# A change to a kernel

A Trainium2 kernel in raw Bass. Each change is traced through the code before it is run; then its result is given, and at the end why.

## The inputs

From the reference program:

~~~python
D_MODEL = 1024
BATCH = 1
SEQ = 256
DEPTH = 2
CONV_WIDTH = D_MODEL // 2
CONV_GROUPS = 8
CONV_K = 3
HEAD_DIM = 64
ATT_WIDTH = D_MODEL - CONV_WIDTH
ATT_HEADS = ATT_WIDTH // HEAD_DIM
IN_WIDTH = 3 * CONV_WIDTH + 3 * ATT_WIDTH
MOBA_BLOCK = 256
MOBA_TOPK = 3
QUERY_CHUNK = 32
ROPE_THETA = 10000.0
N_GROUPS = 4
EXPERTS_PER_GROUP = 4
N_EXPERTS = N_GROUPS * EXPERTS_PER_GROUP
TOP_K_IN_GROUP = 2
D_FF_EXPERT = D_MODEL // 4
EPS = 1e-6
NEG = -1e30
kernel_name = "hymba_conv_moba_hmoe_adaln"
_drawn_inputs = setup_inputs
def setup_inputs(seed: int = 0) -> dict:
    key = jax.random.key(seed)
    ks = jax.random.split(key, 24)
    f32 = jnp.float32
    D, L = D_MODEL, DEPTH
    def nrm(k, shape, s):
        return jax.random.normal(k, shape, f32) * s
    x = jax.random.normal(ks[0], (BATCH, SEQ, D), f32)
    c = jax.random.normal(ks[1], (BATCH, D), f32)
    offset = jax.random.randint(ks[2], (BATCH, 1), 0, 4096, dtype=jnp.int32)
    positions = offset + jnp.arange(SEQ, dtype=jnp.int32)[None, :]
    return {
        "x": x,
        "c": c,
        "positions": positions,
        "norm1_g": 1.0 + nrm(ks[3], (L, D), 0.02),
        "norm2_g": 1.0 + nrm(ks[4], (L, D), 0.02),
        "w_ada": nrm(ks[5], (L, D, 6 * D), 0.5 * D ** -0.5),
        "b_ada": nrm(ks[6], (L, 6 * D), 0.02),
        "w_in": nrm(ks[7], (L, D, IN_WIDTH), D ** -0.5),
        "conv_w": nrm(ks[8], (L, CONV_K, CONV_WIDTH), CONV_K ** -0.5),
        "q_norm_g": 1.0 + nrm(ks[9], (L, HEAD_DIM), 0.02),
        "k_norm_g": 1.0 + nrm(ks[10], (L, HEAD_DIM), 0.02),
        "conv_out_g": 1.0 + nrm(ks[11], (L, CONV_WIDTH), 0.02),
        "attn_out_g": 1.0 + nrm(ks[12], (L, ATT_WIDTH), 0.02),
        "w_out": nrm(ks[13], (L, D, D), D ** -0.5),
        "w_router_group": nrm(ks[14], (L, D, N_GROUPS), D ** -0.5),
        "b_router_group": nrm(ks[15], (L, N_GROUPS), 0.01),
        "w_router_expert": nrm(ks[16], (L, D, N_EXPERTS), D ** -0.5),
        "b_router_expert": nrm(ks[17], (L, N_EXPERTS), 0.01),
        "w_gate": nrm(ks[18], (L, N_EXPERTS, D, D_FF_EXPERT), D ** -0.5),
        "w_up": nrm(ks[19], (L, N_EXPERTS, D, D_FF_EXPERT), D ** -0.5),
        "w_down": nrm(ks[20], (L, N_EXPERTS, D_FF_EXPERT, D), D_FF_EXPERT ** -0.5),
    }
def setup_inputs(seed=0):
    import zlib
    import numpy as np
    out = dict(_drawn_inputs(seed))
    spreads = {}
    factors = {'norm1_g': 4.453,
     'norm2_g': 4.272,
     'q_norm_g': 8.0,
     'k_norm_g': 8.0,
     'conv_out_g': 6.026,
     'attn_out_g': 6.671,
     'b_router_group': 6.695,
     'b_router_expert': 8.0}
    for name, (base, spread) in spreads.items():
        noise = np.random.default_rng([zlib.crc32(name.encode()), seed]).standard_normal(out[name].shape)
        drawn = base * np.exp(spread * noise) if base else spread * noise
        out[name] = __import__('jax').numpy.asarray(drawn.astype(out[name].dtype))
    for name, factor in factors.items():
        out[name] = (out[name] * factor).astype(out[name].dtype)
    return out
~~~

## The kernel

This version passes the check below. Parts that the changes do not touch are left out, as marked.

~~~python
from contextlib import ExitStack
import concourse.bass as bass
import numpy as np
from concourse import mybir
ALU = mybir.AluOpType
ACT = mybir.ActivationFunctionType
AX = mybir.AxisListType
F32 = mybir.dt.float32
F32R = mybir.dt.float32r
I32 = mybir.dt.int32
P = 128
EPS = 1e-6
# ... lines 13 to 20 left out
RING = 6
RAW = 10
# ... lines 23 to 25 left out
def trunk(nc, x, c, positions, norm1_g, norm2_g, w_ada, b_ada, w_in, conv_w, q_norm_g, k_norm_g,
          conv_out_g, attn_out_g, w_out, w_rg, b_rg, w_re, b_re, w_gate, w_up, w_down, out):
    _, S, D = x.shape
    L = norm1_g.shape[0]
# ... lines 30 to 33 left out
    NE, _, F = w_gate.shape[1:]
# ... lines 35 to 37 left out
    T = S // P
    KD = D // P
# ... lines 40 to 43 left out
    NP = NE // 2
# ... lines 45 to 48 left out
    win_v = w_in.rearrange("l (k p) n -> l p k n", p=P)
# ... lines 50 to 55 left out
    with ExitStack() as ctx:
        def sb(name, shape, dt=F32):
            return ctx.enter_context(nc.sbuf_tensor(name, shape, dt))
        def sem(name):
            return ctx.enter_context(nc.semaphore(name))
        ps = ctx.enter_context(nc.psum_tensor("ps", [P, 8, 512], F32))
        raw = sb("raw", [P, RAW, 2048])
        whi = sb("whi", [P, RING, 1024], F32R)
        wlo = sb("wlo", [P, RING, 1024], F32R)
# ... lines 65 to 67 left out
        act_hi = sb("act_hi", [P, KD, S], F32R)
        act_lo = sb("act_lo", [P, KD, S], F32R)
        tokmaj = sb("tokmaj", [P, T, D])
# ... lines 71 to 80 left out
        ident = sb("ident", [P, P])
        ones = sb("ones", [P, P])
# ... lines 83 to 102 left out
        before = sb("before", [P, P])
# ... lines 104 to 108 left out
        logit4 = wflat[:, 2368:2368 + S]
# ... lines 110 to 122 left out
        xn_hi = act_hi[:, :, :].rearrange("p k s -> p (k s)").rearrange("p (t d) -> p t d", t=T)
        xn_lo = act_lo[:, :, :].rearrange("p k s -> p (k s)").rearrange("p (t d) -> p t d", t=T)
        hg = (qkT[:, :, :, :].rearrange("p w c s -> p (w c) s"),
              cbc[:, :, :, :].rearrange("p a c s -> p (a c) s"))
# ... lines 127 to 133 stand in the diff
        hidT = wflat[:, 1024:1536].rearrange("p (b k s) -> p b k s", b=2, k=2)
        r_land = qkT[:, :, :, :].rearrange("p w c s -> p (w c s)")
# ... lines 136 to 145 left out
        gqk_in = sem("gqk_in")
        rw_ready = sem("rw_ready")
        lines_in = sem("lines_in")
        lines_T = sem("lines_T")
        raw_full = [sem(f"raw_full{r}") for r in range(RAW)]
        gate_bias = sem("gate_bias")
        gate_row_ready = sem("gate_row_ready")
        gate_out = sem("gate_out")
        gate_full = sem("gate_full")
        out_done = sem("out_done")
# ... lines 156 to 165 left out
        mod_ready = sem("mod_ready")
# ... lines 167 to 170 left out
        xn_ready = [sem(f"xn_ready{t}") for t in range(T)]
        xn_upper = sem("xn_upper")
        xT_done = sem("xT_done")
        hf_raw = sem("hf_raw")
# ... lines 175 to 231 left out
        scatter_done = sem("scatter_done")
# ... lines 233 to 249 left out
        chunks = [("A0", 0), ("A1", 0)]
# ... lines 251 to 253 left out
        steps_before = [sum(1 for kind, _ in chunks[:i] if kind != "G") for i in range(len(chunks))]
        chunk_units = [4 if kind in ("A0", "A1") else KD for kind, _ in chunks]
# ... lines 256 to 277 left out
        ring_slot, landed = {}, {}
        counts, pos = [0] * RAW, 0
        for unit in stream:
# ... lines 281 to 287 stand in the diff
        NPAR = 2 + 4 * L
        NLINES = 6
        @block.sync
        def _(sp):
            def load(unit):
                kind, l, i = unit
                r = ring_slot[unit]
                dst = raw[:, r, :]
                if kind == "a":
                    which, layer = chunks[l]
                    row = ada_v[layer, :, i, :]
                    if which in ("A0", "A1"):
                        c0 = 512 * int(which == "A1")
                        for j in range(2):
                            sp.dma_start(dst.rearrange("p (j v n) -> p j v n", j=2, v=2)[:, j, :, :],
                                         ada_v[layer, :, 2 * i + j, 0:2 * D].rearrange("p (v n) -> p v n", v=2)
                                         [:, :, c0:c0 + 512]).then_inc(raw_full[r], 16)
                        return
                    if which == "G":
                        src = row.rearrange("p (g n) -> p g n", g=2)[:, :, 2 * D:3 * D]
                        dst = dst.rearrange("p (g n) -> p g n", g=2)
                    else:
                        src = row[:, 0:2 * D] if which == "A" else row[:, 3 * D:5 * D]
# ... lines 311 to 319 stand in the diff
                                 wout_v[l, s, :, 2 * half:2 * half + 2, :]).then_inc(raw_full[r], 16)
                elif kind == "g":
                    e, h = i
                    parts = dst.rearrange("p (g k f) -> p g k f", g=2, k=4)
                    for g, w in enumerate((gate_v, up_v)):
                        sp.dma_start(parts[:, g, :, :], w[l, e, h]).then_inc(raw_full[r], 16)
                else:
                    sp.dma_start(dst.rearrange("p (k n) -> p k n", k=2), down_v[l, i]
                                 ).then_inc(raw_full[r], 16)
            def wait_free(unit):
                kind, l, i = unit
                if kind == "a":
                    sp.wait_ge(ada_used, units_before[l] + i + 1)
                elif kind == "w":
                    sp.wait_ge(lo_done, HALVES * l + 2 * i + 2)
                elif kind == "g":
                    sp.wait_ge(gu_used, 2 * (NP * l + i[0] // 2) + i[1] + 1)
                else:
                    sp.wait_ge(down_used, 2 * (NP * l + i // 2 + 1))
            def extra_loads(l):
                sp.wait_ge(over_known, l + 1)
                with sp.If(sp.value_load(over_i[0:1, l:l + 1], min_val=0, max_val=1) > 0):
                    sp.wait_ge(gu_used, 2 * NP * (l + 1))
                    for e in range(NE):
                        for part in range(3):
                            sp.wait_ge(x_used, 3 * NE * l + 3 * e + part)
                            if part < 2:
                                dst = stage.rearrange("p (g k f) -> p g k f", g=2, k=4)
                                for g, w in enumerate((gate_v, up_v)):
                                    sp.dma_start(dst[:, g, :, :], w[l, e, part]).then_inc(x_full, 16)
                            else:
                                sp.dma_start(stage.rearrange("p (k n) -> p k n", k=2), down_v[l, e]
                                             ).then_inc(x_full, 16)
                with sp.Else():
                    sp.sem_inc(x_full, X_LOADS)
            sp.dma_start(c_col[:, :], c.rearrange("a (p k) -> (a p) k", k=KD)).then_inc(c_landed, 16)
            holder = [None] * RAW
            for unit in stream:
                if unit[0] == "x":
                    extra_loads(unit[1])
                    continue
                r = ring_slot[unit]
                if holder[r] is not None:
                    wait_free(holder[r])
                holder[r] = unit
                load(unit)
            for t in range(T):
                sp.wait_ge(res_ready, T * (L - 1) + t + 1)
                sp.dma_start(out_v[:, t, :], res[:, t, :]).then_inc(out_done, 16)
            sp.wait_ge(out_done, 16 * T)
        @block.gpsimd
        def _(pool):
# ... lines 372 to 377 left out
            pool.memset(ident[:, :], 0.0).then_inc(pool_step, 1)
# ... lines 379 to 397 left out
            def load(dst, src):
                pool.dma_start(dst, src).then_inc(par_in, 16)
# ... lines 400 to 402 left out
            pool.wait_ge(mod_ready, 2)
# ... lines 404 to 406 left out
            for l in range(L):
                for w, dst in ((w_rg, rg_in), (w_re, re_in)):
                    rows = w[l].rearrange("(h p k) n -> h p (k n)", h=2, k=4)
                    for h in range(2):
                        load(dst[:, l, h, :], rows[h])
# ... lines 412 to 430 left out
        def _(act):
# ... lines 432 to 436 left out
            def lines(dst, src):
                act.dma_start(dst, src).then_inc(lines_in, 16)
# ... lines 439 to 444 left out
            lines(mix_rows[2 * L:5 * L, :], conv_w.rearrange("l r n -> (l r) n"))
            def split_half(l, i):
# ... lines 447 to 457 stand in the diff
                split_half(l, 2 * u)
                split_half(l, 2 * u + 1)
            def ada_out(kind, l):
                q = chunk_of[(kind, l)]
                act.wait_ge(ada_used, units_before[q + 1])
                if q > 0:
                    act.wait_ge(mod_sum, steps_before[q])
                if kind == "M":
                    act.wait_ge(gate_full, 16 * (l + 1))
                act.activation(mod_rows[:, :], ps[:, 6, :], ACT.Copy).then_inc(mod_evac, 1)
# ... lines 468 to 471 left out
            def norm_evac(m, banks):
                act.wait_ge(mod_ready, m + 2 if m > 0 else 1)
                for bank in banks:
                    act.wait_ge(xT_done, 4 * m + bank + 1)
                    for j in (2 * bank, 2 * bank + 1):
                        ins = act.activation(hf[:, j, :], ps[:, bank, (j % 2) * S:(j % 2 + 1) * S],
                                             ACT.Identity, scale=mod_t[:, m % 2, 1, j:j + 1],
                                             bias=mod_t[:, m % 2, 0, j:j + 1])
                    ins.then_inc(hf_act, 1)
# ... lines 481 to 485 left out
                           ACT.Copy).then_inc(crep_ready, 1)
            act.wait_ge(crep_ready, 3)
# ... lines 488 to 508 stand in the diff
                ins.then_inc(hf_act, 1)
            for l in range(L):
                n0 = HALVES * l
                m = 2 * l
                if l > 0:
                    act.activation(stat[:, 62:63], eps_col, ACT.Sqrt)
                    for t in range(T):
                        act.wait_ge(res_ready, T * (l - 1) + t + 1)
                        act.activation(tokmaj[:, t, :], res[:, t, :], ACT.Square, accum_out=stat[:, t:t + 1]
# ... lines 518 to 524 stand in the diff
                    bank = (4, 0)[w]
                    for t in range(T):
                        ins = act.activation(tokmaj[:, t, w * AW:(w + 1) * AW], ps[:, bank + t, :],
# ... lines 528 to 538 left out
                def pT_out(u):
                    act.wait_ge(pT_done, 4 * l + u + 1)
# ... lines 541 to 546 stand in the diff
                qk_out(1)
                split(l, 7)
# ... lines 549 to 552 left out
                act.activation(cb, ps[:, 2:4, :].rearrange("p a (b s) -> p (a b) s", s=S),
                               ACT.Copy).then_inc(proj_evac, 1)
                split(l, 8)
                split(l, 9)
                act.wait_ge(unit_used, n0 + 16)
                act.activation(cc, ps[:, 4:6, :].rearrange("p a (b s) -> p (a b) s", s=S),
                               ACT.Copy).then_inc(proj_evac, 1)
                split(l, 10)
                act.wait_ge(rw_ready, 1)
                for w in range(2):
                    act.wait_ge(qkT_done, 2 * l + w + 1)
                    bank = (0, 2)[w]
                    act.activation(qkT[:, w, :, :],
                                   ps[:, bank:bank + 2, :].rearrange("p a (b s) -> p (a b) s", s=S),
# ... lines 567 to 569 left out
                split(l, 11)
                split_half(l, 24)
                pT_out(0)
                pT_out(1)
                split_half(l, 25)
                exps(2)
                exps(3)
                split(l, 13)
                pT_out(2)
                pT_out(3)
                split_half(l, 28)
# ... lines 581 to 585 left out
                act.activation(cb[:, 0, :], ps[:, 7, S:2 * S], ACT.Sqrt, scale=1.0 / CW,
                               bias=eps_col).then_inc(croot, 1)
                split_half(l, 29)
# ... lines 589 to 591 left out
                ada_out("M", l)
# ... lines 593 to 608 left out
                act.activation(tokmaj[:, 0, :].rearrange("p (h k q) -> p h q k", h=2, k=4),
                               res[:, 0, :].rearrange("p (h q k) -> p h q k", h=2, k=4),
                               ACT.Copy, scale=stat[:, 0:1]).then_inc(xn_ready[0], 1)
                act.wait_ge(xn_ready[0], m + 1)
                act.activation(xn_hi[:, 0, :], tokmaj[:, 0, :], ACT.Copy).then_inc(xhi_ready, 1)
                root(m, 1)
                act.wait_ge(rstd_ready, T * l + 2)
                act.activation(tokmaj[:, 1, 512:D].rearrange("p (k q) -> p q k", k=4),
                               res[:, 1, 512:D].rearrange("p (q k) -> p q k", k=4),
                               ACT.Copy, scale=stat[:, 1:2]).then_inc(xn_upper, 1)
                act.wait_ge(mod_ready, m + 2)
                for pair, bank in ((1, 5), (3, 1)):
                    act.wait_ge(xT_done, 4 * m + pair + 1)
                    for j in (2 * pair, 2 * pair + 1):
                        ins = act.activation(hf[:, j, :], ps[:, bank, (j % 2) * S:(j % 2 + 1) * S],
# ... lines 624 to 626 left out
                act.wait_ge(xn_ready[1], m + 1)
                act.wait_ge(xn_upper, l + 1)
                act.activation(xn_hi[:, 1, :], tokmaj[:, 1, :], ACT.Copy).then_inc(xhi_ready, 1)
                act.wait_ge(rows_done, l + 1)
                act.activation(logit4, ps[:, 4, 0:S], ACT.Copy).then_inc(rows_ready, 1)
                if l + 1 < L:
                    ada_out("A", l + 1)
                def piece_out(q, g):
                    act.wait_ge(gather_done, 4 * (NQ * l + q) + g + 1)
                    bank = g if q == 0 else 1
                    for j in range(2):
                        k = 2 * g + j
                        ins = act.activation(hg[q % 2][:, k, :], ps[:, bank, j * S:(j + 1) * S], ACT.Identity,
# ... lines 640 to 646 left out
                for a in range(4):
                    act.wait_ge(selT_done, 4 * l + a + 1)
                    act.activation(selT[:, 4 * a:4 * a + 4, :],
                                   ps[:, 4 + a, :].rearrange("p (b s) -> p b s", s=P), ACT.Copy
                                   ).then_inc(selT_ready, 1)
                def y_high(p):
                    for n in range(2):
                        act.wait_ge(yg_ready, 2 * (NP * l + p) + n + 1)
# ... lines 655 to 669 stand in the diff
                    act.wait_ge(gu_used, 2 * E + 2)
                    if p >= 2:
# ... lines 672 to 677 left out
                        act.wait_ge(down_used, 2 * (E - 1))
                    act.activation(hidT[:, p % 2, :, :], ps[:, 0, 0:2 * P].rearrange("p (k s) -> p k s", k=2),
# ... lines 680 to 686 stand in the diff
                    for k in range(KD):
                        ins = act.activation(hfx[:, k, :], ps[:, k // 2, (k % 2) * S:(k % 2 + 1) * S],
# ... lines 689 to 702 left out
        def _(dve):
# ... lines 704 to 713 left out
            def split_half(l, i):
                n = HALVES * l + i
                dve.wait_ge(hi_done, n + 1)
                dve.tensor_tensor(wlo[:, slot(n), :],
                                  raw[:, ring_slot[("w", l, i // 2)], (i % 2) * 1024:(i % 2 + 1) * 1024],
                                  whi[:, slot(n), :].bitcast(F32), ALU.subtract).then_inc(lo_done, 1)
            def split(l, u):
                split_half(l, 2 * u)
                split_half(l, 2 * u + 1)
            def square_sum(t, cols, out):
                return dve.tensor_tensor_reduce(out=tokmaj[:, t, cols], in0=res[:, t, cols], in1=res[:, t, cols],
                                                scale=1.0, scalar=0.0, op0=ALU.mult, op1=ALU.add,
                                                accum_out=out)
            def token_scale(m, t):
                dve.wait_ge(rstd_root, T * m + t + 1)
                link(dve.reciprocal(stat[:, t:t + 1], stat[:, 2 + t:3 + t]))
                dst, src = tokmaj[:, t, :], res[:, t, :]
                if m % 2:
                    dst = dst.rearrange("p (h k q) -> p h q k", h=2, k=4)
                    src = src.rearrange("p (h q k) -> p h q k", h=2, k=4)
                dve.tensor_scalar(dst, src, stat[:, t:t + 1], None, ALU.mult).then_inc(xn_ready[t], 1)
# ... lines 735 to 765 left out
            dve.tensor_tensor(r_sum[:, :], ident[:, 0:NR], ident[:, 32:32 + NR], ALU.add).then_inc(rsum_ready, 1)
            for i in (2, 3):
                dve.wait_ge(rsum_ready, i - 1)
                dve.tensor_tensor(r_sum[:, :], r_sum[:, :], ident[:, 32 * i:32 * i + NR], ALU.add
# ... lines 770 to 777 left out
            def first_modulation(a):
# ... lines 779 to 783 left out
                dve.scalar_tensor_tensor(out=mod_t[:, 0, 1, ks], in0=mod_t[:, 0, 1, ks], scalar=1.0,
                                         in1=mod_col[:, 0, ks, 6 * L], op0=ALU.add, op1=ALU.mult
                                         ).then_inc(mod_ready, 1)
            def modulation(kind, l):
                h = 0 if kind == "A" else 1
                step = steps_before[chunk_of[(kind, l)]]
                dve.wait_ge(mod_sum, step + 1)
# ... lines 791 to 794 left out
                dve.wait_ge(mod_read, step + 1)
                dve.scalar_tensor_tensor(out=mod_t[:, h, 1, :], in0=mod_t[:, h, 1, :], scalar=1.0,
                                         in1=mod_col[:, h, :, (6 + h) * L + l], op0=ALU.add, op1=ALU.mult
                                         ).then_inc(mod_ready, 1)
# ... lines 799 to 803 left out
            def activation_parts(l, banks):
                for bank in banks:
                    dve.wait_ge(hf_act, 6 * l + bank + 1)
                    js = slice(2 * bank, 2 * bank + 2)
                    link(dve.tensor_copy(act_hi[:, js, :], hf[:, js, :]))
                    dve.tensor_tensor(act_lo[:, js, :], hf[:, js, :], act_hi[:, js, :].bitcast(F32),
                                      ALU.subtract).then_inc(act_ready, 1)
            first_modulation(0)
# ... lines 812 to 821 stand in the diff
                    for t in range(T):
# ... lines 823 to 829 stand in the diff
                    dve.wait_ge(crep_ready, 4)
                for w in range(2):
                    for s in range(2):
                        for half in range(2):
                            hs = slice(half * HH, half * HH + HH)
                            ins = dve.tensor_tensor(
# ... lines 836 to 841 stand in the diff
                    cols = slice(w * AW, (w + 1) * AW)
                    squares = wflat[:, w * 1024:(w + 1) * 1024]
                    link(dve.tensor_tensor(squares.rearrange("p (t d) -> p t d", t=T), tokmaj[:, :, cols],
                                           tokmaj[:, :, cols], ALU.mult))
# ... lines 846 to 849 left out
                split(l, 6)
                head_squares(1)
                split(l, 7)
                dve.wait_ge(qk_root, l + 1)
                link(dve.reciprocal(stat[:, 4:36], stat[:, 4:36]))
                for t in range(T):
                    qk = tokmaj[:, t, :].rearrange("p (h d) -> p h d", d=HD)
# ... lines 857 to 859 left out
                    for s in range(2):
                        for w in range(2):
                            ins = dve.tensor_tensor(
                                parts[s][:, w * AW:(w + 1) * AW].rearrange("p (h d) -> p h d", d=HD),
                                tokmaj[:, t, w * AW:(w + 1) * AW].rearrange("p (h d) -> p h d", d=HD),
# ... lines 865 to 867 left out
                    q4 = tokmaj[:, t, :].rearrange("p (h a d) -> p h a d", a=2, d=HH)
# ... lines 869 to 872 left out
                    split(l, 8 + t)
                split(l, 10)
# ... lines 875 to 972 left out
                dve.tensor_scalar(tokmaj[:, 1, 0:512].rearrange("p (k q) -> p q k", k=4),
                                  res[:, 1, 0:512].rearrange("p (q k) -> p q k", k=4),
                                  stat[:, 1:2], None, ALU.mult).then_inc(xn_ready[1], 1)
                dve.wait_ge(mod_ready, m + 2)
                for pair, bank in ((0, 4), (2, 0)):
                    dve.wait_ge(xT_done, 4 * m + pair + 1)
# ... lines 979 to 1059 left out
                def y_parts(p):
# ... lines 1061 to 1065 left out
                        dve.tensor_tensor(y_f[:, cols], ps[:, 2 + n, :], gates[:, 1, cols], ALU.mult
                                          ).then_inc(yg_ready, 1)
# ... lines 1068 to 1082 stand in the diff
                                             in0=ps[:, 0, F:2 * F].rearrange("p (q k) -> p q k", k=2),
                                             scalar=cw[:, p:p + 1],
                                             in1=sil[:, p % 2, :].rearrange("p (q k) -> p q k", k=2),
                                             op0=ALU.mult, op1=ALU.mult
# ... lines 1087 to 1093 stand in the diff
                    return dve.tensor_tensor(row, row, ps[:, 4 + 2 * t:6 + 2 * t, :], ALU.add)
                dve.wait_ge(over_known, l + 1)
# ... lines 1096 to 1123 left out
        def _(pe):
            def ada_acc(kind, l, ks):
                q = chunk_of[(kind, l)]
                if ks[0] == 0 and q > 0:
                    pe.wait_ge(mod_evac, steps_before[q])
                    before_q = sum(1 for name, _ in chunks[:q] if name == "G")
                    if before_q:
                        pe.wait_ge(gate_row_ready, before_q)
                for k in ks:
                    unit = ("a", q, k)
                    pe.wait_ge(raw_full[ring_slot[unit]], landed[unit])
                    for i in range(4):
                        row = 2 * k + i // 2 if q < 2 else k
                        ins = pe.matmul(ps[32 * i:32 * i + 32, 6, :], c_rep[:, row, :],
                                        raw[:, ring_slot[unit], i * 512:(i + 1) * 512],
                                        start=(k == 0), stop=(k == chunk_units[q] - 1), skip_group_check=True)
                    ins.then_inc(ada_used, 1)
            def first_cols(a):
                pe.wait_ge(mod_evac, a + 1)
                if a > 0:
                    pe.wait_ge(mod_read, a)
                for j in range(4):
                    ins = pe.matmul(ps[:, 7, 2 * j:2 * j + 2], mod_rows[:, j * P:(j + 1) * P], rowsel2[:, :],
                                    start=True, stop=True)
                ins.then_inc(mod_sum, 1)
            def ada_cols(kind, l):
# ... lines 1150 to 1152 left out
                    pe.wait_ge(mod_read, steps_before[q])
                for j in range(4):
# ... lines 1155 to 1160 stand in the diff
                    for pair, bank in enumerate(banks):
                        if m % 2 and t == T - 1 and pair == 2:
                            pe.wait_ge(xn_upper, m // 2 + 1)
                        for j in (2 * pair, 2 * pair + 1):
                            ins = pe.transpose(ps[:, bank, (j % 2) * S + t * P:(j % 2) * S + (t + 1) * P],
                                               tokmaj[:, t, j * P:(j + 1) * P], ident[:, :])
                        if t == T - 1:
                            ins.then_inc(xT_done, 1)
            acts = (act_hi, act_lo)
            def wait_half(l, i):
# ... lines 1171 to 1179 stand in the diff
            pe.wait_ge(crep_ready, 2)
            ada_acc("A0", 0, range(0, 1))
            pe.wait_ge(lines_in, 16 * NLINES)
            for h in range(2):
                for k in range(KD):
# ... lines 1185 to 1187 left out
                    pe.transpose(ps[:, 4, c0:c0 + 8 * L], rows, ident[0:8 * L, 0:8 * L])
            for j in range(KC):
                c0 = 16 * L * KD + 5 * L * j
# ... lines 1191 to 1212 stand in the diff
                                    ins = pe.matmul(ps[:, bank + j // 2, (j % 2) * S:(j % 2 + 1) * S],
                                                    w[pw][:, kk * 512 + j * P:kk * 512 + (j + 1) * P],
                                                    acts[pa][:, k, :], start=(k == 0 and p == 0 and j % 2 == 0),
                                                    stop=(k == KD - 1 and p == 2), skip_group_check=True)
                        else:
                            for t in range(T):
                                for p, (pa, pw) in enumerate(PASSES):
                                    ins = pe.matmul(ps[:, bank + t, :], acts[pa][:, k, t * P:(t + 1) * P],
                                                    w[pw][:, kk * 512:(kk + 1) * 512],
                                                    start=(k == 0 and p == 0), stop=(k == KD - 1 and p == 2))
                    ins.then_inc(unit_used, 1)
                for u in range(6):
                    i, part = u % 3, u // 3
                    if l == 0 and i == 2 and part == 0:
                        pe.wait_ge(hf_raw, 1)
                    elif i == 2 and part == 0:
                        pe.wait_ge(act_ready, 4 * l + 4)
                    for half in range(2):
                        if i == 0:
                            pe.wait_ge(act_ready, 4 * l + 2 * part + half + 1)
# ... lines 1233 to 1240 stand in the diff
                    for cpair in range(H // 2):
                        for t in range(T):
                            a0 = (cpair % 2) * S + t * P
                            ins = pe.transpose(ps[:, bank + cpair // 2, a0:a0 + P],
                                               tokmaj[:, t, w * AW + cpair * P:w * AW + (cpair + 1) * P],
                                               ident[:, :])
# ... lines 1247 to 1250 left out
                def scores(u):
                    for h, bank, _ in heads(u):
                        rows = slice((h % 2) * HD, (h % 2) * HD + HD)
                        for t in range(T):
                            cols = slice(0, P) if t == 0 else slice(P, 384)
                            ins = pe.matmul(ps[:, bank, cols], qkT[rows, 0, h // 2, t * P:(t + 1) * P],
                                            qkT[rows, 1, h // 2, 0:(t + 1) * P], start=True, stop=True)
                    ins.then_inc(scores_done, 1)
                def probs_T(u):
                    pe.wait_ge(exp_done, 4 * l + u + 1)
                    for h, bank, p in heads(u):
                        for q in range(3):
                            ins = pe.transpose(ps[:, bank, q * P:(q + 1) * P], p[:, q * P:(q + 1) * P],
                                               ident[:, :])
# ... lines 1265 to 1276 left out
                for half in range(4):
                    in_half(12 + half, 4, 2 * half, True)
                ada_acc("G", l, range(0, 4))
# ... lines 1280 to 1282 left out
                ada_acc("G", l, range(4, 8))
# ... lines 1284 to 1311 left out
                def out_half(s, half, t, ns):
                    w = wait_half(l, 24 + 4 * s + half)
# ... lines 1314 to 1342 left out
                for half in range(4):
                    out_half(1, half, 1, (1,)).then_inc(unit_used, 1)
# ... lines 1345 to 1381 left out
                def gather(q, g):
                    if q > 0:
                        pe.wait_ge(hg_ready, 4 * (NQ * l + q) + g)
                    bank = g if q == 0 else 1
                    for j in range(2):
                        k = 2 * g + j
                        for t in range(T):
                            for part in range(2):
                                ins = pe.matmul(ps[:, bank, j * S:(j + 1) * S], xn[part][:, t, k * P:(k + 1) * P],
                                                sel[:, t, 256 * q:256 * (q + 1)], start=(t == 0 and part == 0),
                                                stop=(t == T - 1 and part == 1))
                    ins.then_inc(gather_done, 1)
                def gate_up(p, h):
# ... lines 1395 to 1398 left out
                    for i in range(2):
                        unit = ("g", l, (2 * p + i, h))
                        pe.wait_ge(raw_full[ring_slot[unit]], landed[unit])
                        ws.append(raw[:, ring_slot[unit], :].rearrange("p (g k f) -> p g k f", g=2, k=4))
                    for kk in range(4):
                        k = 4 * h + kk
                        if p % 2 == 0 and kk % 2 == 0:
                            pe.wait_ge(hg_ready, 4 * (NQ * l + p // 2) + k // 2 + 1)
                        for i in range(2):
                            c0 = (p % 2) * P + i * SLOTS
                            ins = pe.matmul(ps[i * SLOTS:(i + 1) * SLOTS, 0, :], hg[p // 2 % 2][:, k, c0:c0 + SLOTS],
                                            ws[i][:, :, kk, :], start=(k == 0), stop=(k == KD - 1),
                                            skip_group_check=True)
                    ins.then_inc(gu_used, 1)
                def hid_transpose(p):
                    E = NP * l + p
                    pe.wait_ge(hid_ready, E + 1)
                    for kk in range(2):
                        ins = pe.transpose(ps[:, 0, kk * P:(kk + 1) * P], hid[:, p % 2, kk * P:(kk + 1) * P], ident[:, :])
                    ins.then_inc(hidT_done, 1)
                def down(p):
# ... lines 1420 to 1422 left out
                    for i in range(2):
                        unit = ("d", l, 2 * p + i)
                        pe.wait_ge(raw_full[ring_slot[unit]], landed[unit])
                        ws.append(raw[:, ring_slot[unit], :])
                    for n in range(2):
                        if p > 0:
                            pe.wait_ge(yg_ready, 2 * (E - 1) + n + 1)
                        for kk in range(2):
                            for i in range(2):
                                c0 = kk * D + n * 512
                                ins = pe.matmul(ps[i * SLOTS:(i + 1) * SLOTS, 2 + n, :],
                                                hidT[:, p % 2, kk, i * SLOTS:(i + 1) * SLOTS], ws[i][:, c0:c0 + 512],
                                                start=(kk == 0), stop=(kk == 1), skip_group_check=True)
                        ins.then_inc(down_used, 1)
                def scatter(p, ns=(0, 1)):
# ... lines 1438 to 1453 stand in the diff
                for g in range(4):
                    gather(0, g)
# ... lines 1456 to 1458 left out
                if l + 1 < L:
                    pe.wait_ge(mod_ready, m + 3)
                pe.wait_ge(over_known, l + 1)
                for p in range(NP):
                    for t in range(T):
                        i = 2 * p + t
                        ins = pe.transpose(ps[:, 4 + i // 4, (i % 4) * P:(i % 4 + 1) * P],
                                           sel[:, t, p * P:(p + 1) * P].bitcast(F32), ident[:, :])
# ... lines 1467 to 1475 left out
                for p in range(NP - 1):
# ... lines 1477 to 1484 left out
                    if p >= 2:
                        scatter(p - 2)
# ... lines 1487 to 1491 left out
                gate_up(NP - 1, 1)
                scatter(NP - 3, (0,))
# ... lines 1494 to 1502 stand in the diff
                        for t in range(T):
                            c0 = (k % 2) * S + t * P
                            ins = pe.transpose(ps[:, k // 2, c0:c0 + P], tokmaj[:, t, k * P:(k + 1) * P], ident[:, :])
# ... lines 1506 to 1508 left out
                    for e in range(NE):
                        loads = X_LOADS * l + 16 * 5 * e
                        for half in range(2):
                            pe.wait_ge(x_full, loads + 32 * (half + 1))
                            w = stage.rearrange("p (g k f) -> p g k f", g=2, k=4)
                            for kk in range(4):
                                k = 4 * half + kk
                                for t in range(T):
                                    ins = pe.matmul(ps[:, t, :], hfx[:, k, t * P:(t + 1) * P], w[:, :, kk, :],
# ... lines 1518 to 1520 left out
                        for t in range(T):
                            for kk in range(2):
                                c0 = (2 * t + kk) * P
                                ins = pe.transpose(ps[:, 2, c0:c0 + P], hid[:, t, kk::2], ident[:, :])
# ... lines 1525 to 1527 left out
                        for t in range(T):
                            for kk in range(2):
                                for n in range(2):
                                    c0 = kk * D + n * 512
                                    ins = pe.matmul(ps[:, 4 + 2 * t + n, :], hidT_x[:, t, kk, :], stage[:, c0:c0 + 512],
# ... lines 1533 to 1538 stand in the diff
                    pe.sem_inc(x_hidT, NE)
_INS = ["x", "c", "positions", "norm1_g", "norm2_g", "w_ada", "b_ada", "w_in", "conv_w", "q_norm_g",
        "k_norm_g", "conv_out_g", "attn_out_g", "w_out", "w_router_group", "b_router_group",
        "w_router_expert", "b_router_expert", "w_gate", "w_up", "w_down"]
def kernel(**inputs):
# ... lines 1544 to 1552 left out
    shape = tuple(inputs["x"].shape)
# ... lines 1554 to 1557 left out
~~~

## The check

Each version is built for the chip and then run in the instruction-level simulator with its race detector on. The run must end, and the outputs must be finite and agree with the reference within bounds. A version can fail by a data race, a semaphore race, a deadlock, NaN or inf, wrong values, a read of memory that it has not written, or a refusal by the build. The simulator fills memory that was never written with NaN and refuses most reads of bytes that still belong to an earlier tile.

## Change 1, to the kernel above

~~~diff
--- before.py
+++ after.py
@@ -127,7 +127,7 @@
         sel = whi[:, 0:2, :]
         selT = wlo[:, 0:2, :].rearrange("p a (b s) -> p (a b) s", s=P)
         y_pair = (whi[:, 2, :], wlo[:, 2, :])
-        y_last = tuple(a[:, 0:4, :].rearrange("p k s -> p (k s)") for a in (act_hi, act_lo))
+        y_spare = (whi[:, 5, :], wlo[:, 5, :])
         y_f = v_sb[:, :, :].rearrange("p t d -> p (t d)")
         sil = wflat[:, 0:2 * F].rearrange("p (b f) -> p b f", b=2)
         hid = wflat[:, 2 * F:4 * F].rearrange("p (b f) -> p b f", b=2)
@@ -281,7 +281,8 @@
             if unit[0] == "x":
                 continue
             r = pos % RAW
-            counts[r] += 32 if unit[0] == "g" or unit[0] == "a" and unit[1] < 2 else 16
+            pieces = 2 if unit[0] == "g" or unit[0] == "a" and unit[1] < 2 or unit == ("w", 0, 0) else 1
+            counts[r] += 16 * pieces
             ring_slot[unit], landed[unit] = r, counts[r]
             pos += 1
         block = ctx.enter_context(nc.Block())
@@ -311,9 +312,11 @@
                     sp.dma_start(dst, src).then_inc(raw_full[r], 16)
                 elif kind == "w" and i < 12:
                     blk, half = in_unit(i)
-                    sp.dma_start(dst.rearrange("p (k n) -> p k n", k=4),
-                                 win_v[l, :, 4 * half:4 * half + 4, blk * 512:(blk + 1) * 512]
-                                 ).then_inc(raw_full[r], 16)
+                    step = 2 if unit == ("w", 0, 0) else 4
+                    for k0 in range(0, 4, step):
+                        sp.dma_start(dst.rearrange("p (k n) -> p k n", k=4)[:, k0:k0 + step, :],
+                                     win_v[l, :, 4 * half + k0:4 * half + k0 + step, blk * 512:(blk + 1) * 512]
+                                     ).then_inc(raw_full[r], 16)
                 elif kind == "w":
                     s, half = (i - 12) // 2, i % 2
                     sp.dma_start(dst.rearrange("p (k n) -> p k n", k=2),
@@ -447,11 +450,13 @@
                 n = HALVES * l + i
                 unit = ("w", l, i // 2)
                 r = ring_slot[unit]
-                act.wait_ge(raw_full[r], landed[unit])
+                act.wait_ge(raw_full[r], landed[unit] - 16 * int(n == 0))
                 if n >= RING:
                     act.wait_ge(unit_used, n - RING + 1)
                 if l > 0 and i < RING and slot(n) < 3:
                     act.wait_ge(scatter_done, (NP + 1) * l)
+                elif l > 0 and i == 2:
+                    act.wait_ge(scatter_done, (NP + 1) * l - 2)
                 act.activation(whi[:, slot(n), :], raw[:, r, (i % 2) * 1024:(i % 2 + 1) * 1024], ACT.Copy
                                ).then_inc(hi_done, 1)
             def split(l, u):
@@ -488,21 +493,22 @@
             act.activation(sincos[:, :, :, :], ang[:, 0:2, :, :], ACT.Sin).then_inc(crep_ready, 1)
             for t in range(T):
                 root(0, t)
+            ada_out("A0", 0)
+            split_half(0, 0)
+            norm_evac(0, range(2))
+            split_half(0, 1)
+            split(0, 1)
             for bank in (2, 3):
                 act.wait_ge(xT_done, bank + 1)
                 ins = act.activation(hf[:, 2 * bank:2 * bank + 2, :],
                                      ps[:, bank, :].rearrange("p (j s) -> p j s", j=2), ACT.Copy)
             ins.then_inc(hf_raw, 1)
-            ada_out("A0", 0)
-            split_half(0, 0)
-            norm_evac(0, range(2))
-            split_half(0, 1)
-            for u in range(1, 5):
-                split(0, u)
+            split(0, 2)
             ada_out("A1", 0)
-            act.wait_ge(mod_ready, 2)
-            act.wait_ge(hf_raw, 1)
             for bank in (2, 3):
+                split_half(0, 4 + bank)
+                act.wait_ge(mod_ready, 2)
+                act.wait_ge(hf_raw, 1)
                 for j in (2 * bank, 2 * bank + 1):
                     ins = act.activation(hf[:, j, :], hf[:, j, :], ACT.Identity, scale=mod_t[:, 0, 1, j:j + 1],
                                          bias=mod_t[:, 0, 0, j:j + 1])
@@ -518,7 +524,7 @@
                                        ).then_inc(rstd_sum, 1)
                         root(m, t)
                     norm_evac(m, range(4))
-                    for i in range(3, 10):
+                    for i in range(3, 8):
                         split_half(l, i)
                 def qk_out(w):
                     act.wait_ge(unit_used, n0 + 8 + 2 * w)
@@ -541,6 +547,7 @@
                     b0 = PAIR_BANK[u]
                     act.activation(work[:, u // 2, 2 * (u % 2):2 * (u % 2) + 2, :], ps[:, b0:b0 + 2, 0:384],
                                    ACT.Copy).then_inc(pT_ready, 1)
+                split(l, 4)
                 split(l, 5)
                 qk_out(0)
                 split(l, 6)
@@ -655,15 +662,12 @@
                         if n == 0 and p > 0 and p != NP - 2:
                             act.wait_ge(scatter_done, (NP + 1) * l + p - int(p == NP - 1))
                         cols = slice(n * 512, (n + 1) * 512)
-                        y_hi = (y_last if p == NP - 2 else y_pair)[0]
+                        y_hi = (y_spare if p == NP - 2 else y_pair)[0]
                         act.activation(y_hi[:, cols], y_f[:, cols], ACT.Copy).then_inc(yhi_ready, 1)
                 for p in range(NP):
                     E = NP * l + p
                     q = p // 2 + 1
                     if p == NP - 1:
-                        if l + 1 < L:
-                            for i in range(3):
-                                split_half(l + 1, i)
                         y_high(p - 1)
                     if q < NQ:
                         piece_out(q, 2 * (p % 2))
@@ -680,7 +684,11 @@
                                    ACT.Copy).then_inc(hidT_ready, 1)
                     if 0 < p < NP - 1:
                         y_high(p - 1)
+                if l + 1 < L:
+                    split(l + 1, 0)
                 y_high(NP - 1)
+                if l + 1 < L:
+                    split_half(l + 1, 2)
                 act.wait_ge(over_known, l + 1)
                 with act.If(act.value_load(over_i[0:1, l:l + 1], min_val=0, max_val=1) > 0):
                     act.wait_ge(x_in, l + 1)
@@ -812,10 +820,12 @@
             split_half(0, 0)
             activation_parts(0, range(2))
             split_half(0, 1)
-            for u in range(1, 5):
+            for u in range(1, 3):
                 split(0, u)
             first_modulation(1)
-            activation_parts(0, range(2, 4))
+            for bank in (2, 3):
+                split_half(0, 4 + bank)
+                activation_parts(0, range(bank, bank + 1))
             for l in range(L):
                 n0 = HALVES * l
                 if l > 0:
@@ -823,7 +833,7 @@
                         token_scale(2 * l, t)
                 if l > 0:
                     activation_parts(l, range(4))
-                    for i in range(3, 10):
+                    for i in range(3, 8):
                         split_half(l, i)
                 if l == 0:
                     dve.wait_ge(gqk_in, 32)
@@ -836,6 +846,7 @@
                                 trig[:, s, :, w, hs], sincos[:, 1 - s, :, :],
                                 g_qk[:, l, w, hs].unsqueeze(1).to_broadcast([P, T, HH]), ALU.mult)
                 link(ins)
+                split(l, 4)
                 split(l, 5)
                 def head_squares(w):
                     dve.wait_ge(proj_evac, 5 * l + 1 + w)
@@ -1068,15 +1079,12 @@
                     for n in range(2):
                         dve.wait_ge(yhi_ready, 2 * (NP * l + p) + n + 1)
                         cols = slice(n * 512, (n + 1) * 512)
-                        y_hi, y_lo = y_last if p == NP - 2 else y_pair
+                        y_hi, y_lo = y_spare if p == NP - 2 else y_pair
                         dve.tensor_tensor(y_lo[:, cols], y_f[:, cols], y_hi[:, cols].bitcast(F32), ALU.subtract
                                           ).then_inc(ylo_ready, 1)
                 for p in range(NP):
                     E = NP * l + p
                     if p == NP - 1:
-                        if l + 1 < L:
-                            for i in range(3):
-                                split_half(l + 1, i)
                         y_parts(p - 1)
                     dve.wait_ge(sil_done, E + 1)
                     dve.scalar_tensor_tensor(out=hid[:, p % 2, :].rearrange("p (k q) -> p q k", k=2),
@@ -1087,7 +1095,11 @@
                                              ).then_inc(hid_ready, 1)
                     if 0 < p < NP - 1:
                         y_parts(p - 1)
+                if l + 1 < L:
+                    split(l + 1, 0)
                 y_parts(NP - 1)
+                if l + 1 < L:
+                    split_half(l + 1, 2)
                 def moe_row(t):
                     dve.wait_ge(scatter_done, (NP + 1) * l + NP + t)
                     row = res[:, t, :].rearrange("p (a b) -> p a b", a=2)
@@ -1155,6 +1167,18 @@
                     rows = mod_rows[:, j * P:(j + 1) * P] if kind == "A" else mod_rows[:, j::4]
                     ins = pe.matmul(ps[:, 7, 4 * j:4 * j + 4], rows, rowsel[:, :], start=True, stop=True)
                 ins.then_inc(mod_sum, 1)
+            def spin(bank, n):
+                for _ in range(n):
+                    pe.matmul(ps[:, bank, 0:P], ident[:, :], ones[:, :], start=True, stop=True)
+            def first_transposes(banks):
+                for t in range(T):
+                    pe.wait_ge(xn_ready[t], 1)
+                    for bank in banks:
+                        for j in (2 * bank, 2 * bank + 1):
+                            ins = pe.transpose(ps[:, bank, (j % 2) * S + t * P:(j % 2) * S + (t + 1) * P],
+                                               tokmaj[:, t, j * P:(j + 1) * P], ident[:, :])
+                        if t == T - 1:
+                            ins.then_inc(xT_done, 1)
             def transposes(m, banks=(0, 1, 2, 3)):
                 for t in range(T):
                     pe.wait_ge(xn_ready[t], m + 1)
@@ -1171,9 +1195,6 @@
                 n = HALVES * l + i
                 pe.wait_ge(lo_done, n + 1)
                 return whi[:, slot(n), :], wlo[:, slot(n), :]
-            def spin(bank, n):
-                for _ in range(n):
-                    pe.matmul(ps[:, bank, 0:P], ident[:, :], ones[:, :], start=True, stop=True)
             pe.wait_ge(const_ready, 2)
             spin(5, 20)
             pe.wait_ge(rowsel_ready, 1)
@@ -1191,22 +1212,24 @@
                 ins = pe.transpose(ps[:, 4, c0:c0 + 5 * L], mix_rows[:, j * P:(j + 1) * P],
                                    ident[0:5 * L, 0:5 * L])
             ins.then_inc(lines_T, 1)
-            ada_acc("A0", 0, range(1, 2))
-            spin(5, 4)
-            transposes(0)
-            ada_acc("A0", 0, range(2, 4))
+            ada_acc("A0", 0, range(1, 3))
+            first_transposes((0, 1))
+            ada_acc("A0", 0, range(3, 4))
             first_cols(0)
-            spin(5, 12)
+            first_transposes((2, 3))
+            spin(5, 6)
             for l in range(L):
                 n0 = HALVES * l
                 if l > 0:
+                    spin(1, 11)
                     transposes(2 * l)
+                    spin(5, 4)
                 def in_half(n, bank, k0, by_channel):
                     w = wait_half(l, n)
                     for kk in range(2):
-                        if n == 4 and l == 0 and kk == 1:
-                            first_cols(1)
                         k = k0 + kk
+                        if l == 0 and n == 4 and kk == 1:
+                            ada_acc("A1", 0, range(2, 4))
                         if by_channel:
                             for j in range(KC):
                                 for p, (pa, pw) in enumerate(PASSES):
@@ -1233,8 +1256,10 @@
                         elif i == 1 and part == 0 and half == 0:
                             pe.wait_ge(act_ready, 4 * l + 2)
                         in_half(2 * u + half, (4, 0, 2)[i], 4 * part + 2 * half, i == 2)
-                    if l == 0 and u < 2:
-                        ada_acc("A1", 0, range(2 * u, 2 * u + 2))
+                        if l == 0 and u == 2 and half == 0:
+                            first_cols(1)
+                    if l == 0 and u == 1:
+                        ada_acc("A1", 0, range(0, 2))
                 def qk_transposes(w):
                     bank = (0, 2)[w]
                     pe.wait_ge(proj_evac, 5 * l + 2 + w)
@@ -1438,16 +1463,18 @@
                     E = NP * l + p
                     if p == 0:
                         pe.wait_ge(selT_ready, 4 * (l + 1))
-                    ys = y_last if p == NP - 2 else y_pair
-                    for n in ns:
+                    ys = y_spare if p == NP - 2 else y_pair
+                    order = [(n, t) for n in ns for t in range(T)]
+                    if p == NP - 1:
+                        order = [(n, t) for t in range(T) for n in ns]
+                    for n, t in order:
                         pe.wait_ge(ylo_ready, 2 * E + n + 1)
-                        for t in range(T):
-                            for part in range(2):
-                                ins = pe.matmul(ps[:, 4 + 2 * t + n, :], selT[:, 2 * p + t, :],
-                                                ys[part][:, n * 512:(n + 1) * 512],
-                                                start=(p == 0 and part == 0), stop=(p == NP - 1 and part == 1))
-                            if n == 1 and (t == T - 1 or p == NP - 1):
-                                ins.then_inc(scatter_done, 1)
+                        for part in range(2):
+                            ins = pe.matmul(ps[:, 4 + 2 * t + n, :], selT[:, 2 * p + t, :],
+                                            ys[part][:, n * 512:(n + 1) * 512],
+                                            start=(p == 0 and part == 0), stop=(p == NP - 1 and part == 1))
+                        if n == 1 and (t == T - 1 or p == NP - 1):
+                            ins.then_inc(scatter_done, 1)
                 pe.wait_ge(xlo_ready, T * (l + 1))
                 pe.wait_ge(hf_dve, 2 * (l + 1))
                 pe.wait_ge(sel_ready, NQ * l + 1)
@@ -1494,9 +1521,9 @@
                 hid_transpose(NP - 1)
                 scatter(NP - 3, (1,))
                 down(NP - 1)
-                scatter(NP - 2)
                 pe.wait_ge(over_known, l + 1)
                 with pe.If(pe.value_load(over_i[0:1, l:l + 1], min_val=0, max_val=1) > 0):
+                    scatter(NP - 2)
                     scatter(NP - 1)
                     pe.wait_ge(yg_ready, 2 * NP * (l + 1))
                     for k in range(KD):
@@ -1533,6 +1560,7 @@
                                                     start=(e == 0 and kk == 0), stop=(e == NE - 1 and kk == 1))
                         ins.then_inc(x_used, 1)
                 with pe.Else():
+                    scatter(NP - 2)
                     scatter(NP - 1)
                     pe.sem_inc(x_in, 1)
                     pe.sem_inc(x_used, 3 * NE)
~~~

### Trace

**1. Hunks in order.**
- `y_last` (views of act_hi/act_lo) becomes `y_spare`, slot 5 of whi and wlo.
- `landed` for `("w", 0, 0)` counts 32. Its load becomes two `dma_start` calls, each adding 16 to `raw_full[r]`.
- ACT `split_half` waits for `landed - 16` when n == 0, and gains a `scatter_done` wait for i == 2 when l > 0.
- The ACT and DVE prologues are reordered: halves 6 and 7 interleave with banks 2 and 3, and halves 8 and 9 move to `split(l, 4)`.
- The next layer's halves 0, 1 and 2 move around `y_high(NP - 1)` and `y_parts(NP - 1)`.
- PE: `spin` moves up, `first_transposes` is new, A0/A1 accumulation and `first_cols` move, and spins on banks 1 and 5 are added.
- The last scatter runs t-major, and `scatter(NP - 2)` moves into both branches of the overflow test.

**2. Split load, addresses.** `step = 2` gives k0 = 0 and 2. The destination is viewed as k = 4 by n = 512, so the first DMA fills raw columns 0:1024 and the second 1024:2048. The source rows are `4 * half + k0` to `+ 2`, which match. Half n = 0 reads `raw[:, r, 0:1024]`, exactly the first DMA's bytes. Shapes and counts agree: two pieces give 32.

**3. Split load, semaphore.** Let B be the value of `raw_full[r]` before this unit, so landed = B + 32. Any earlier holder of the slot has been consumed through `wait_free` before the load. The sync engine then issues both DMAs back to back:
`for k0 in range(0, 4, step): sp.dma_start(...).then_inc(raw_full[r], 16)`.
There is no wait between them. ACT waits `landed[unit] - 16 * int(n == 0)`, which is B + 16. Does B + 16 mean the first DMA has landed? The Trainium skill (DMA: Bandwidth & Descriptors) says each of up to 16 engines posts its own +1 as its share lands, that completion is not FIFO per issuing engine, and that with two DMAs in flight on one semaphore the later one's early completions can fill the earlier one's count. Eight increments from the first plus eight from the second meet B + 16 while half the engines' shares of columns 0:1024 are missing. Nothing else closes it: `act.activation(whi[:, slot(n), :], raw[:, r, 0:1024])` follows directly, with only `n >= RING` and `l > 0` waits between, neither true for n = 0. The intervening ACT work (`ada_out("A0", 0)`) waits on other units. DVE's half 0 waits only on `hi_done`, so it inherits the gap. This is a wait that different increments can meet.

**4. Do other shared-semaphore loads behave alike?** The "g" units and A0/A1 units also post two 16s, but their readers wait for `landed[unit]`, both pieces. `lines_in` is awaited at `16 * NLINES`, and `x_full` at multiples of 32 with `x_used` before the next part. None of these waits for a part of the pending total. Only n = 0 does. For half 1 the wait is the full B + 32, which is sound.

**5. Prologue deadlock?** ACT's A0 evacuation needs `ada_acc` k = 0..3; PE issues 0, 1–2, `first_transposes((0, 1))`, 3, then `first_cols(0)`. The first transposes need `xn_ready`, which follows `root(0, t)`, issued before `ada_out`. `norm_evac` gets mod_ready 1 from `first_modulation(0)` and xT_done 1 and 2. Banks 2 and 3 come after `first_cols(0)` and supply 3 and 4. Half 4 needs only `lo_done` 5, and `split(0, 2)` precedes `ada_out("A1", 0)`. PE finishes A1 units 2 and 3 inside half 4, and `first_cols(1)` follows that half. DVE then reaches `first_modulation(1)` after half 5. Halves 6 and 7 need `unit_used` 1 and 2, supplied by halves 0 and 1. No cycle appears.

**6. xT_done order.** It is incremented only at t = T-1 of each `first_transposes` call, once per bank: 1, 2, then 3, 4. ACT's `bank + 1` matches. Banks 0 to 3 receive the same addresses as before.

**7. `y_spare` and next-layer halves.** The formula for `slot` is not printed. The earlier code split halves 0..2 of the next layer before `y_high(NP - 2)`. A full `(NP + 1) * l` wait there could never be met, so those halves occupy slots 3 to 5. RING = 6 with consecutive slots gives half 2 slot 5, the slot of `y_spare`. The new wait is `(NP + 1) * l - 2`: p = 0..NP-2 post NP-1 per layer, which is exactly completion of `scatter(NP - 2)`. ACT's overwrite is therefore ordered, and DVE's wlo overwrite follows `hi_done`. Half 2 sits after `y_high(NP - 1)`, and `scatter(NP - 2)` needs only the earlier `y_parts(NP - 2)`.

**8. Last scatter.** Order (0,0), (1,0), (0,1), (1,1) as (n, t) waits for ylo n + 1 at each pair. The increments fall after t = 0's banks 4 and 5 and after t = 1's banks 6 and 7; `moe_row(t)` waits NP + t and reads `4 + 2t:6 + 2t`. Reader and writer use different banks. Both branches contain `scatter(NP - 2)`, so counts match.

**9. Added spins.** `spin(5, 6)` precedes layer 0's bank 4/5 matmuls on the same engine; the bank had spins before. `spin(5, 4)` follows transposes that wait for `xn_ready` of both tokens, which DVE posts after reading bank 5 in `moe_row`. `spin(1, 11)` comes before that wait; on the ordinary path bank 1's last printed reads are ACT's `piece_out`, and gate_up consumed those through `hg_ready`. ident and ones were already spin operands.

**10. Weighing.** The one open fault is step 3's partial wait: B + 16 on a semaphore with two unordered 16-increments in flight. It occurs at the first weight half, early in the program, and is present however the transfers are timed. The unordered read of raw is its consequence, but the cause is the ambiguous wait, so a semaphore race is the expected first report. If the detector names the bytes first, it would be a data race. The remaining hunks hold on the printed lines.

Verdict before the run: it fails with a semaphore race (chance of passing: 6 in 100).

### Result

The version failed with a semaphore race.

~~~text
SemaphoreRace: Activation (I-877) waits for semaphore $112 raw_full4 >= 16, which can be met by SP (I-61) (incremented it to 16) and also by SP (I-62) (incremented it to 32): on hardware the wait may pass after either.
~~~

## Trying a fix

Step 3 of the trace found this. I-61 and I-62 are the two pieces of unit `("w", 0, 0)`, both adding 16 to `raw_full4`; I-877 is half 0's wait. The repair gives the first piece a semaphore of its own, which keeps the early start.

~~~diff
--- before.py
+++ after.py
@@ -149,4 +149,5 @@
         lines_T = sem("lines_T")
         raw_full = [sem(f"raw_full{r}") for r in range(RAW)]
+        w0_front = sem("w0_front")
         gate_bias = sem("gate_bias")
         gate_row_ready = sem("gate_row_ready")
@@ -282,5 +283,5 @@
                 continue
             r = pos % RAW
-            pieces = 2 if unit[0] == "g" or unit[0] == "a" and unit[1] < 2 or unit == ("w", 0, 0) else 1
+            pieces = 2 if unit[0] == "g" or unit[0] == "a" and unit[1] < 2 else 1
             counts[r] += 16 * pieces
             ring_slot[unit], landed[unit] = r, counts[r]
@@ -317,5 +318,5 @@
                         sp.dma_start(dst.rearrange("p (k n) -> p k n", k=4)[:, k0:k0 + step, :],
                                      win_v[l, :, 4 * half + k0:4 * half + k0 + step, blk * 512:(blk + 1) * 512]
-                                     ).then_inc(raw_full[r], 16)
+                                     ).then_inc(w0_front if k0 + step < 4 else raw_full[r], 16)
                 elif kind == "w":
                     s, half = (i - 12) // 2, i % 2
@@ -451,5 +452,8 @@
                 unit = ("w", l, i // 2)
                 r = ring_slot[unit]
-                act.wait_ge(raw_full[r], landed[unit] - 16 * int(n == 0))
+                if n == 0:
+                    act.wait_ge(w0_front, 16)
+                else:
+                    act.wait_ge(raw_full[r], landed[unit])
                 if n >= RING:
                     act.wait_ge(unit_used, n - RING + 1)
~~~

Each wait now has one transfer behind it: half 0 reads columns 0:1024 after `w0_front` reaches 16, half 1 the rest after `raw_full4` reaches 16. `landed` drops by 16 with the count, so later holders of the slot stay consistent, and `wait_free` covers both halves through `lo_done`. One more semaphore is used. The remaining risk is a second fault in the moved halves, `y_spare` or the spins, which rest partly on left-out lines. Chance of passing: 85 in 100.

The patched version passed the check.

The run confirms that the two pieces no longer meet one count; the patched version was not run on a chip. The patch cures the fault and adds no wait between the transfers: half 0 still starts on its own piece, and the price is one semaphore. The printed code shows no second place to mend. The moved halves, `y_spare`, the scatter order and the spins passed together, and none was tested alone.

## Why change 1 failed

The rule that decides is the message's own and agrees with the Trainium skill (DMA: Bandwidth & Descriptors): a count that leaves out one of two DMAs in flight on the same semaphore is no proof that either has landed. A chip could read stale bytes too. Before the change, `("w", 0, 0)` was a single DMA and half 0 waited for the full `landed[unit]`, so no other increment was pending on that count.

The trace in hindsight. Step 3 decided it, with the true cause; its B is 0 in the message.

Two false statements, neither of which touches the verdict. Step 4 says that `x_full` is awaited at multiples of 32. With `loads = X_LOADS * l + 16 * 5 * e`, expert 1's first wait at l = 0 is for 80 + 32 = 112, which is no multiple of 32. It is still the whole total posted by then, so the step's conclusion stands. Step 5: "Half 4 needs only `lo_done` 5". At l == 0, u == 2 the code also has `pe.wait_ge(hf_raw, 1)`, and the kk == 1 trip calls `ada_acc("A1", 0, range(2, 4))`, which waits on `raw_full`. ACT posts `hf_raw` before `split(0, 2)`, so no cycle follows from it.

Step 7 infers slots 3 to 5 from the old order, since `slot` is left out. Step 9 rests on printed reads only, and leaves the overflow path's bank 1 unexamined. The patched version keeps the moved prologue, `y_spare`, the reordered scatter and the spins, so the simulator found no fault in them on the path that ran.

To carry over. When one load is split into several DMAs so that a consumer can start on the first piece, check each wait for less than the full total on a semaphore that they share. Every increment that the wait does not count must be ordered after the wait or after the increments that it counts. Pieces in flight together have no such order, so a piece that is to be awaited alone then needs a semaphore that the others do not add to.
